# A change to a kernel

A Trainium2 kernel in Tile for eight cores. Each change is traced through the code before it is run; then its result is given, and at the end why.

## The inputs

From the reference program:

~~~python
D_MODEL = 1024
BATCH = 1
SEQ = 1024
DEPTH = 1
HEAD_DIM = 64
NA_HEADS = 8
NA_WIDTH = NA_HEADS * HEAD_DIM
NA_KR_MAX = 8
NA_KC = 16
GRID_W = 64
WG_HEADS = 8
WG_KV_HEADS = 2
WG_WIDTH = WG_HEADS * HEAD_DIM
WG_KV_WIDTH = WG_KV_HEADS * HEAD_DIM
WINDOW = 128
WG_BLOCK = 128
N_EXPERTS = 16
EC_CAPACITY_FACTOR = 2
D_FF = 2048
IN_SPLITS = (NA_WIDTH, NA_WIDTH, NA_WIDTH, WG_WIDTH, WG_KV_WIDTH, WG_KV_WIDTH, D_MODEL, D_MODEL)
IN_WIDTH = sum(IN_SPLITS)
LN_EPS = 1e-5
DN_ALPHA = (2 * DEPTH) ** 0.25
DN_BETA = (8 * DEPTH) ** -0.25
NEG_INF = -1e30
kernel_name = "hybrid_natten_wgqa_ecmoe_deepnorm"
_drawn_inputs = setup_float32
def setup_float32(seed: int = 0) -> dict:
    key = jax.random.key(0)
    ks = jax.random.split(key, 17)
    f = jnp.float32
    nrm = lambda k, shape, s: jax.random.normal(k, shape, f) * s
    L = DEPTH
    return {
        "x": nrm(ks[0], (BATCH, SEQ, D_MODEL), 1.0),
        "w_in": nrm(ks[1], (L, D_MODEL, IN_WIDTH), D_MODEL ** -0.5),
        "b_in": nrm(ks[2], (L, IN_WIDTH), 0.01),
        "rpb": nrm(ks[3], (L, NA_HEADS, 2 * NA_KR_MAX - 1, 2 * NA_KC - 1), 0.02),
        "sink": nrm(ks[4], (L, WG_HEADS), 0.5),
        "w_branch_a": nrm(ks[5], (L, NA_WIDTH, D_MODEL), DN_BETA * NA_WIDTH ** -0.5),
        "w_branch_b": nrm(ks[6], (L, WG_WIDTH, D_MODEL), DN_BETA * WG_WIDTH ** -0.5),
        "w_out": nrm(ks[7], (L, D_MODEL, D_MODEL), DN_BETA * D_MODEL ** -0.5),
        "ln1_g": 1.0 + nrm(ks[8], (L, D_MODEL), 0.02),
        "ln1_b": nrm(ks[9], (L, D_MODEL), 0.01),
        "w_router": nrm(ks[10], (L, D_MODEL, N_EXPERTS), D_MODEL ** -0.5),
        "w_gate": nrm(ks[11], (L, N_EXPERTS, D_MODEL, D_FF), D_MODEL ** -0.5),
        "w_up": nrm(ks[12], (L, N_EXPERTS, D_MODEL, D_FF), D_MODEL ** -0.5),
        "w_down": nrm(ks[13], (L, N_EXPERTS, D_FF, D_MODEL), DN_BETA * D_FF ** -0.5),
        "ln2_g": 1.0 + nrm(ks[14], (L, D_MODEL), 0.02),
        "ln2_b": nrm(ks[15], (L, D_MODEL), 0.01),
    }
def setup_float32(seed=0):
    import zlib
    import numpy as np
    out = dict(_drawn_inputs(seed))
    spreads = {}
    factors = {'b_in': 8.0,
     'rpb': 43.795,
     'sink': 8.0,
     'ln1_g': 2.751,
     'ln1_b': 5.488,
     'ln2_g': 8.262,
     'ln2_b': 16.474}
    for name, (base, spread) in spreads.items():
        noise = np.random.default_rng([zlib.crc32(name.encode()), seed]).standard_normal(out[name].shape)
        drawn = base * np.exp(spread * noise) if base else spread * noise
        out[name] = __import__('jax').numpy.asarray(drawn.astype(out[name].dtype))
    for name, factor in factors.items():
        out[name] = (out[name] * factor).astype(out[name].dtype)
    return out
def setup_inputs():
    return {k: jnp.asarray(v).astype(jnp.bfloat16) for k, v in setup_float32(0).items()}
~~~

## The kernel

This version passes the check below. Lines that stand in the diff are not repeated here, as marked.

~~~python
import numpy as np
import ml_dtypes
from concourse import mybir
import concourse.bass as bass
from concourse.kernels.custom_comms import mesh
BF = mybir.dt.bfloat16
F32 = mybir.dt.float32
I32 = mybir.dt.int32
Op = mybir.AluOpType
Act = mybir.ActivationFunctionType
X = mybir.AxisListType.X
G8 = [list(range(8))]
NEG = -1e30
ALPHA = 2.0 ** 0.25
KS = [0, 8, 24, 32]
def input_shard_spec():
    A = ("core_a", "core_b", "hbm")
    return {
        "w_gate": (None, A, None, None),
        "w_up": (None, A, None, None),
        "w_down": (None, A, None, None),
# ... lines 22 to 42 stand in the diff
    d = np.abs(s - q).astype(np.float32)
    out = np.zeros((8, 128, 384), np.float32)
    for h in range(8):
        out[h] = np.where(d <= 128, -(2.0 ** -(h + 1)) * d, NEG)
    return out
# ... lines 48 to 56 stand in the diff
    c_idx = nc.inline_tensor((1023 - tok).astype(np.int32).reshape(128, 16), name="c_idx")
# ... lines 58 to 64 stand in the diff
    def close(cm):
        cm.__exit__(None, None, None)
    psum_cm = tc.psum_pool(name="ps", bufs=1)
    ps = psum_cm.__enter__()
    def mm_tile(shape=(128, 512), dt=F32, name="mm"):
        return ps.tile(list(shape), dt, name=name, tag="mm", bufs=4)
    def tr_tile(shape=(128, 1024), dt=BF, name="tr"):
        return ps.tile(list(shape), dt, name=name, tag="tr", bufs=2)
    def acc_tile(shape=(128, 512), dt=F32, name="acc"):
        return ps.tile(list(shape), dt, name=name, tag="acc", bufs=2)
    flip = [0]
    def evac(o, i):
        flip[0] ^= 1
        if flip[0]:
# ... lines 79 to 148 stand in the diff
    for e in range(2):
        for j in range(4):
            for n in ("w_gate", "w_up"):
                pieces.append((e, n, j, ins[n][0, e].rearrange("(k p) f -> p k f", p=128)[:, :, 512 * j:512 * (j + 1)]))
        for j in range(4):
            pieces.append((e, "w_down", j, ins["w_down"][0, e].rearrange("(c p) f -> p c f", p=128)[:, 4 * j:4 * (j + 1), :]))
    W = {}
    def load_piece(i, pool, tag):
        e, n, j, src = pieces[i]
        shp = [128, 8, 512] if n != "w_down" else [128, 4, 1024]
        wt = pool.tile(shp, BF, name=f"w{i}", tag=tag)
        h = shp[1] // 2
# ... lines 161 to 276 stand in the diff
        load_piece(i, R2, f"s{i}")
    mixT = B.tile([128, 8, 128], BF, name="mixT")
    for c4 in range(2):
        pa, pb = mm_tile(), mm_tile()
        for c in range(4):
            cc = c4 * 4 + c
            for h in range(8):
                nc.tensor.matmul(pa[:, c * 128:(c + 1) * 128], wab[0:64, h, cc * 128:(cc + 1) * 128], rec[0:64, h, :],
# ... lines 285 to 324 stand in the diff
    nm = B.tile([128, 1], F32, name="nm")
    nc.vector.tensor_reduce(nm[:], pl[:, 0:16], X, Op.max, negate=True)
    aff = B.tile([128, 16], F32, name="aff")
    rsum = B.tile([128, 1], F32, name="rsum")
    nc.scalar.activation(aff[:], pl[:, 0:16], Act.Exp, bias=nm[:], scale=1.0, accum_out=rsum[:])
    rinv = B.tile([128, 1], F32, name="rinv")
    nc.vector.reciprocal(rinv[:], rsum[:])
    nc.vector.tensor_scalar(aff[:], aff[:], rinv[:], None, Op.mult)
    af = P.tile([128, 8, 2], F32, name="af")
    mesh.tile_mesh_alltoall_device(tc, af[:], aff[:].rearrange("p (s f) -> p s f", s=8), replica_groups=G8)
    close(cmB)
    cmL, L = open_pool(name="late", side="right", bufs=1, reuse_waits="tile")
    xall = L.tile([128, 8, 1024], BF, name="xall")
    mesh.tile_mesh_allgather_device(tc, xall[:], x1b[:], "R p f -> S p R f", replica_groups=G8)
    aff16 = af[:].rearrange("p a b -> p (a b)")
    key = P.tile([128, 16], F32, name="key")
    nc.vector.tensor_scalar(key[:], aff16, 1e-30, None, Op.add)
    ki = key[:].bitcast(I32)
    nc.vector.tensor_scalar(ki, ki, -1024, None, Op.bitwise_and)
    nc.vector.tensor_tensor(ki, ki, idx[:], Op.bitwise_or)
    def split3(src, nm):
        a3 = P.tile([128, 3, 16], BF, name=f"a3{nm}")
        r1 = P.tile([128, 16], F32, name=f"r1{nm}")
        r2 = P.tile([128, 16], F32, name=f"r2{nm}")
        nc.vector.tensor_copy(a3[:, 0, :], src)
        nc.vector.tensor_tensor(r1[:], src, a3[:, 0, :], Op.subtract)
        nc.vector.tensor_copy(a3[:, 1, :], r1[:])
        nc.vector.tensor_tensor(r2[:], r1[:], a3[:, 1, :], Op.subtract)
        nc.vector.tensor_copy(a3[:, 2, :], r2[:])
        return a3
    k3 = split3(key[:], "k")
    pt = tr_tile()
# ... lines 357 to 362 stand in the diff
            pm = mm_tile()
            for q in range(4):
                i = (hf * 4 + q) * 2 + e
# ... lines 366 to 388 stand in the diff
                kk = k4 * 4 + k
                for j in range(8):
                    nc.tensor.matmul(pm[:, k * 128:(k + 1) * 128], xall[:, j, kk * 128:(kk + 1) * 128], oh[:, j, e, :],
# ... lines 392 to 399 stand in the diff
            nc.tensor.matmul(pg[:, 0:3], oh[:, j, e, :], g3[:, :, 2 * j + e], start=(j == 0), stop=(j == 7))
        nc.vector.tensor_reduce(gate[:, e:e + 1], pg[:, 0:3], X, Op.add)
        pt = tr_tile()
# ... lines 403 to 409 stand in the diff
    ohA = M.tile([128, 8, 2, 128], BF, name="ohA")
    mesh.tile_mesh_alltoall_device(tc, ohA[:].rearrange("p r e f -> p r (e f)"), ohT[:].rearrange("p r e f -> p r (e f)"),
                                   replica_groups=G8)
# ... lines 413 to 420 stand in the diff
            pg, pu = mm_tile(), mm_tile()
            wg_, wu_ = W[(e, "w_gate", j)], W[(e, "w_up", j)]
            for c in range(4):
                for k in range(8):
                    nc.tensor.matmul(pg[:, c * 128:(c + 1) * 128], wg_[:, k, c * 128:(c + 1) * 128], xinT[:, k, e, :],
                                     start=(k == 0), stop=(k == 7))
            for c in range(4):
                for k in range(8):
                    nc.tensor.matmul(pu[:, c * 128:(c + 1) * 128], wu_[:, k, c * 128:(c + 1) * 128], xinT[:, k, e, :],
                                     start=(k == 0), stop=(k == 7))
            tg = M.tile([128, 512], BF, name="tg", tag="tg", bufs=2)
# ... lines 432 to 459 stand in the diff
~~~

## The check

Each version is built for the chip and then run in the instruction-level simulator with its race detector on. The run must end, and the outputs must be finite and agree with the reference within bounds. A version can fail by a data race, a semaphore race, a deadlock, NaN or inf, wrong values, a read of memory that it has not written, or a refusal by the build. The simulator fills memory that was never written with NaN and refuses most reads of bytes that still belong to an earlier tile. Tile gives a tile its slot at its first write; tiles of one tag take their slots in the order in which the code first writes them, while other ready work may be reordered; a deadlock over slots is found when the kernel is built. The race detector takes semaphore waits and drains, with what follows from them, as order. Queue order serves between TensorE's matmuls and transposes, except in the row-tile case below; on another engine it does not order a compute instruction's write after an earlier compute instruction's read, whatever the distance. It also counts as data races, when nothing orders them, two engines on one PSUM bank and 32-partition quadrant, reads included; two matmuls from different row tiles of one tiling mode into one bank and quadrant; and two Pool instructions in which different Q7 cores both read or both write the same 16 partitions, the cores being counted from each operand's start partition. A wait on an engine's compute instruction covers its earlier compute instructions. Most reads of SBUF or PSUM bytes last written under another tensor's name are refused, padding included.

## Change 1, to the kernel above

~~~diff
--- before.py
+++ after.py
@@ -22,21 +22,23 @@
     }
 def _bf(a):
     return np.ascontiguousarray(a).astype(ml_dtypes.bfloat16)
-def _na_mask():
-    m = np.full((128, 8, 12, 32), NEG, np.float32)
-    for h in range(2):
-        for w in range(4):
-            for rr in range(8):
-                for cc in range(16):
-                    r = 8 * h + 7 - rr
-                    c = 16 * w + 15 - cc
-                    r0 = min(max(r - 4, 0), 8)
-                    c0 = min(max(c - 8, 0), 48)
-                    kr = 4 * h + np.arange(12)
-                    kc = KS[w] + np.arange(32)
-                    ok = ((kr >= r0) & (kr < r0 + 8))[:, None] & ((kc >= c0) & (kc < c0 + 16))[None]
-                    m[rr * 16 + cc, h * 4 + w][ok] = 0.0
-    return m.reshape(128, 8 * 384)
+def _na_masks():
+    row = np.full((128, 2, 12), NEG, np.float32)
+    col = np.full((128, 4, 32), NEG, np.float32)
+    for rr in range(8):
+        for cc in range(16):
+            q = rr * 16 + cc
+            for h in range(2):
+                r = 8 * h + 7 - rr
+                r0 = min(max(r - 4, 0), 8)
+                kr = 4 * h + np.arange(12)
+                row[q, h][(kr >= r0) & (kr < r0 + 8)] = 0.0
+            for w in range(4):
+                c = 16 * w + 15 - cc
+                c0 = min(max(c - 8, 0), 48)
+                kc = KS[w] + np.arange(32)
+                col[q, w][(kc >= c0) & (kc < c0 + 16)] = 0.0
+    return np.concatenate([row.reshape(128, 24), col.reshape(128, 128)], 1)
 def _wg_bias():
     q = np.arange(128)[:, None]
     s = np.arange(384)[None] - 128
@@ -48,9 +50,8 @@
 def kernel(tc, ins, outs):
     nc = tc.nc
     out = outs[0]
-    eye = np.eye(128)
-    c_ident = nc.inline_tensor(_bf(np.concatenate([eye, eye[::-1]], 1)), name="c_ident")
-    c_mask = nc.inline_tensor(_bf(_na_mask()), name="c_mask")
+    c_ident = nc.inline_tensor(_bf(np.eye(128)), name="c_ident")
+    c_mask = nc.inline_tensor(_bf(_na_masks()), name="c_mask")
     c_wgb = nc.inline_tensor(_bf(_wg_bias()), name="c_wgb")
     c_iota = nc.inline_tensor(_bf(np.tile(np.arange(128.0)[None], (128, 1))), name="c_iota")
     tok = np.arange(128)[:, None, None] + 128 * np.arange(8)[None, :, None] + np.zeros((1, 1, 2))
@@ -58,7 +59,6 @@
     sel = (np.arange(48)[:, None] % 16 == np.arange(16)[None]).astype(np.float32)
     c_sel = nc.inline_tensor(_bf(sel), name="c_sel")
     rtab_d = nc.dram_tensor("rtab", (24, 64), BF, kind="Internal")
-    pools = []
     def open_pool(**kw):
         cm = tc.sbuf_pool(**kw)
         return cm, cm.__enter__()
@@ -79,70 +79,76 @@
             nc.vector.tensor_copy(o, i)
         else:
             nc.scalar.copy(o, i)
+    fl = lambda a: a.rearrange("p a b -> p (a b)")
     cmP, P = open_pool(name="persist", bufs=1)
     cmR1, R1 = open_pool(name="ring1", bufs=1)
     cmB, B = open_pool(name="poolB", side="right", bufs=1)
     cmA, A = open_pool(name="poolA", bufs=1)
     pid = nc.sync.partition_id()
+    gpid = nc.gpsimd.partition_id()
     xv = ins["x"][0].rearrange("(t p) d -> t p d", p=128)
+    wv = ins["w_in"][0].rearrange("(k p) c -> p k c", p=128)
+    bv = ins["b_in"][0].rearrange("(c o) -> c o", o=1)
+    ident_t = P.tile([128, 128], BF, name="ident")
+    ident = ident_t[:]
+    grow = A.tile([1, 4, 1024], BF, name="grow")
+    rt = A.tile([24, 64], BF, name="rt")
+    nc.gpsimd.memset(rt[:], 0.0)
+    nc.gpsimd.dma_start(out=rt[4:19, 16:47], in_=ins["rpb"][0, bass.ds(gpid, 1)].rearrange("o i j -> (o i) j"))
+    nc.scalar.dma_start(out=ident, in_=c_ident[:, :])
+    for i, n in enumerate(["ln1_g", "ln1_b", "ln2_g", "ln2_b"]):
+        nc.scalar.dma_start(out=grow[:, i, :], in_=ins[n][0:1, :])
     xs = []
+    for t in range(8):
+        xt = A.tile([128, 1024], BF, name=f"x{t}", tag="x", bufs=7)
+        (nc.scalar if t % 2 else nc.sync).dma_start(out=xt[:], in_=xv[t])
+        xs.append(xt)
     wqk = A.tile([128, 8, 384], BF, name="wqk")
-    wv = ins["w_in"][0].rearrange("(k p) c -> p k c", p=128)
-    ident2 = P.tile([128, 256], BF, name="ident2")
-    nc.scalar.dma_start(out=ident2[:], in_=c_ident[:, :])
-    ident, jrev = ident2[:, 0:128], ident2[:, 128:256]
-    for t in range(8):
-        xt = A.tile([128, 1024], BF, name=f"x{t}")
-        (nc.sync if t % 2 else nc.scalar).dma_start(out=xt[:], in_=xv[t])
-        xs.append(xt)
+    wg = A.tile([128, 8, 256], BF, name="wg")
+    bcol = A.tile([128, 3], BF, name="bcol")
+    bgc = A.tile([128, 2], BF, name="bgc")
     kvh = pid // 4
     offs = [pid * 64, pid * 64 + 1536, pid * 64 + 512, kvh * 64 + 2048, pid * 64 + 1024, kvh * 64 + 2176]
     for i, o in enumerate(offs):
         nc.sync.dma_start(out=wqk[:, :, i * 64:(i + 1) * 64], in_=wv[:, :, bass.ds(o, 64)])
-    bcol = A.tile([128, 3], BF, name="bcol")
-    bv = ins["b_in"][0].rearrange("(c o) -> c o", o=1)
-    for i, o in enumerate(offs):
-        nc.sync.dma_start(out=bcol[64 * (i % 2):64 * (i % 2) + 64, i // 2:i // 2 + 1], in_=bv[bass.ds(o, 64), :])
-    rt = A.tile([24, 64], BF, name="rt")
-    nc.vector.memset(rt[:], 0.0)
-    nc.sync.dma_start(out=rt[4:19, 16:47], in_=ins["rpb"][0, bass.ds(pid, 1)].rearrange("o i j -> (o i) j"))
-    nc.sync.dma_start(out=rtab_d[:, :], in_=rt[:])
+    nc.gpsimd.dma_start(out=rtab_d[:, :], in_=rt[:])
     gsk = A.tile([128, 1024], BF, name="gsk")
     for r in range(8):
         src = bass.AP(rtab_d, r * 64, [[1, 16], [1, 1008]])
-        nc.sync.dma_start(out=gsk[r * 16:(r + 1) * 16, 0:1008], in_=src)
-    nmask = A.tile([128, 8, 12, 32], BF, name="nmask")
-    nc.scalar.dma_start(out=nmask[:].rearrange("p a b c -> p (a b c)"), in_=c_mask[:, :])
-    wgb = A.tile([128, 385 + 257], BF, name="wgb")
-    nc.sync.dma_start(out=wgb[:, 0:384], in_=c_wgb[bass.ds(pid, 1)].rearrange("o p k -> (o p) k"))
+        nc.gpsimd.dma_start(out=gsk[r * 16:(r + 1) * 16, 0:1008], in_=src)
+    for i, o in enumerate(offs):
+        nc.sync.dma_start(out=bcol[64 * (i % 2):64 * (i % 2) + 64, i // 2:i // 2 + 1], in_=bv[bass.ds(o, 64), :])
+    for i in range(2):
+        nc.sync.dma_start(out=bgc[:, i:i + 1], in_=bv[bass.ds(pid * 128 + 2304 + 1024 * i, 128), :])
+    nmask = A.tile([128, 152], BF, name="nmask")
+    nc.scalar.dma_start(out=nmask[:], in_=c_mask[:, :])
+    wgb = A.tile([128, 384], BF, name="wgb")
+    nc.sync.dma_start(out=wgb[:], in_=c_wgb[bass.ds(pid, 1)].rearrange("o p k -> (o p) k"))
     skc = A.tile([128, 1], BF, name="skc")
     nc.sync.dma_start(out=skc[:], in_=ins["sink"][0:1, bass.ds(pid, 1)].broadcast_to([128, 1]))
+    for i in range(2):
+        nc.sync.dma_start(out=wg[:, :, i * 128:(i + 1) * 128], in_=wv[:, :, bass.ds(pid * 128 + 2304 + 1024 * i, 128)])
     xo = B.tile([128, 1024], BF, name="xo")
     nc.sync.dma_start(out=xo[:], in_=ins["x"][0, bass.ds(pid * 128, 128), :])
-    wgt = B.tile([128, 8, 2048], BF, name="wgt")
+    wab = B.tile([128, 8, 1024], BF, name="wab")
+    for k in range(0, 8, 4):
+        nc.sync.dma_start(out=wab[0:64, k:k + 4], in_=ins["w_branch_a"][0].rearrange("(h p) d -> p h d", p=64)[:, k:k + 4])
+        nc.sync.dma_start(out=wab[64:128, k:k + 4], in_=ins["w_branch_b"][0].rearrange("(h p) d -> p h d", p=64)[:, k:k + 4])
+    wo = B.tile([128, 8, 1024], BF, name="wo")
     for k in range(0, 8, 2):
-        nc.sync.dma_start(out=wgt[:, k:k + 2, :], in_=wv[:, k:k + 2, 2304:4352])
-    wab = B.tile([128, 8, 1024], BF, name="wab")
-    nc.sync.dma_start(out=wab[0:64], in_=ins["w_branch_a"][0].rearrange("(h p) d -> p h d", p=64))
-    nc.sync.dma_start(out=wab[64:128], in_=ins["w_branch_b"][0].rearrange("(h p) d -> p h d", p=64))
-    wo = B.tile([128, 8, 1024], BF, name="wo")
-    for k in range(0, 8, 4):
-        nc.sync.dma_start(out=wo[:, k:k + 4, :], in_=ins["w_out"][0].rearrange("(k p) d -> p k d", p=128)[:, k:k + 4, :])
-    brow = B.tile([1, 2048], BF, name="brow")
-    nc.scalar.dma_start(out=brow[:], in_=ins["b_in"][0:1, 2304:4352])
+        nc.sync.dma_start(out=wo[:, k:k + 2, :], in_=ins["w_out"][0].rearrange("(k p) d -> p k d", p=128)[:, k:k + 2, :])
     wr = B.tile([128, 8, 16], BF, name="wr")
-    nc.scalar.dma_start(out=wr[:], in_=ins["w_router"][0].rearrange("(k p) e -> p k e", p=128))
-    gb = P.tile([128, 4, 1024], BF, name="gb")
-    for i, n in enumerate(["ln1_g", "ln1_b", "ln2_g", "ln2_b"]):
-        nc.scalar.dma_start(out=gb[:, i, :], in_=ins[n][0:1, :].broadcast_to([128, 1024]))
+    nc.sync.dma_start(out=wr[:], in_=ins["w_router"][0].rearrange("(k p) e -> p k e", p=128))
     iota = P.tile([128, 128], BF, name="iota")
-    nc.scalar.dma_start(out=iota[:], in_=c_iota[:, :])
+    nc.sync.dma_start(out=iota[:], in_=c_iota[:, :])
     idx = P.tile([128, 16], I32, name="idx")
-    nc.scalar.dma_start(out=idx[:], in_=c_idx[:, :])
+    nc.sync.dma_start(out=idx[:], in_=c_idx[:, :])
     sel48 = P.tile([48, 16], BF, name="sel48")
-    nc.scalar.dma_start(out=sel48[:], in_=c_sel[:, :])
+    nc.sync.dma_start(out=sel48[:], in_=c_sel[:, :])
     ones = P.tile([128, 128], BF, name="ones")
     nc.vector.memset(ones[:], 1.0)
+    mhalfc = P.tile([128, 1], BF, name="mhalfc")
+    nc.vector.memset(mhalfc[:], -0.5)
     mhalf = P.tile([128, 1], F32, name="mhalf")
     nc.vector.memset(mhalf[:], -0.5)
     pieces = []
@@ -161,116 +167,144 @@
         nc.sync.dma_start(out=wt[:, 0:h, :], in_=src[:, 0:h, :])
         nc.sync.dma_start(out=wt[:, h:, :], in_=src[:, h:, :])
         W[(e, n, j)] = wt
-    N1, N2 = 2, 9
+    N1, N2 = 4, 11
     for i in range(N1):
         load_piece(i, R1, f"s{i}")
+    gb = P.tile([128, 4, 1024], BF, name="gb")
+    for i in range(4):
+        for hf in range(2):
+            pm = mm_tile()
+            nc.tensor.matmul(pm[:], ones[0:1, :], grow[0:1, i, hf * 512:(hf + 1) * 512], start=True, stop=True)
+            evac(gb[:, i, hf * 512:(hf + 1) * 512], pm[:])
     bna = A.tile([128, 8, 12, 32], BF, name="bna")
+    g2 = A.tile([128, 2, 12, 48], BF, name="g2")
     gv = gsk[:].rearrange("p (i j) -> p i j", j=64)
-    for t in range(8):
-        h, w = t // 4, t % 4
+    for h in range(2):
         i0 = 4 * (1 - h)
-        j0 = 16 + KS[w] - 16 * w
-        nrow = 12
-        nc.gpsimd.tensor_tensor(bna[:, t], gv[:, i0:i0 + nrow, j0:j0 + 32], nmask[:, t], Op.add)
-    nc.gpsimd.tensor_copy(wgb[:, 384:385], skc[:])
-    nc.gpsimd.tensor_copy(wgb[:, 385:641], wgb[:, 0:256])
-    nc.gpsimd.tensor_copy(wgb[:, 641:642], skc[:])
+        nc.gpsimd.tensor_tensor(g2[:, h, :, 0:48], gv[:, i0:i0 + 12, 0:48],
+                                nmask[:, 12 * h:12 * h + 12].unsqueeze(2).broadcast_to([128, 12, 48]), Op.add)
+        for w in range(4):
+            j0 = 16 + KS[w] - 16 * w
+            eng = nc.gpsimd if w % 2 else nc.vector
+            eng.tensor_tensor(bna[:, 4 * h + w], g2[:, h, :, j0:j0 + 32],
+                              nmask[:, 24 + 32 * w:56 + 32 * w].unsqueeze(1).broadcast_to([128, 12, 32]), Op.add)
+    nsk = A.tile([128, 1], F32, name="nsk")
+    nc.vector.tensor_scalar(nsk[:], skc[:], -1.0, None, Op.mult)
+    SW = [A.tile([128, 385], F32, name=f"sw{i}") for i in range(3)]
+    for i in range(3):
+        nc.vector.tensor_copy(SW[i][:, 0:1], nsk[:])
     xT = A.tile([128, 8, 1024], BF, name="xT")
-    for t in range(8):
-        pt = tr_tile()
-        for k in range(8):
-            nc.tensor.transpose(pt[:, k * 128:(k + 1) * 128], xs[t][:, k * 128:(k + 1) * 128], ident)
-        evac(xT[:, :, t * 128:(t + 1) * 128], pt[:].rearrange("p (k c) -> p k c", k=8))
-    qkv = A.tile([128, 3, 1024], BF, name="qkv")
+    kT_ = A.tile([128, 1024], BF, name="kT_")
+    qwg = A.tile([128, 1024], BF, name="qwg")
+    vwT = A.tile([128, 1024], BF, name="vwT")
+    vnT = A.tile([64, 4, 16, 32], BF, name="vnT")
     qna = A.tile([64, 8, 8, 16], BF, name="qna")
+    vwg = A.tile([128, 8, 64], BF, name="vwg")
+    vna = A.tile([128, 4, 4, 64], BF, name="vna")
     for hf in range(2):
+        for t in range(4 * hf, 4 * hf + 4):
+            pt = tr_tile()
+            for k in range(8):
+                nc.tensor.transpose(pt[:, k * 128:(k + 1) * 128], xs[t][:, k * 128:(k + 1) * 128], ident)
+            evac(xT[:, :, t * 128:(t + 1) * 128], pt[:].rearrange("p (k c) -> p k c", k=8))
+        s = slice(hf * 512, (hf + 1) * 512)
         for g in range(3):
             pm = mm_tile()
             for k in range(8):
-                nc.tensor.matmul(pm[:], wqk[:, k, g * 128:(g + 1) * 128], xT[:, k, hf * 512:(hf + 1) * 512],
-                                 start=(k == 0), stop=(k == 7))
+                nc.tensor.matmul(pm[:], wqk[:, k, g * 128:(g + 1) * 128], xT[:, k, s], start=(k == 0), stop=(k == 7))
             if g == 0:
-                nc.vector.tensor_scalar(qna[:, hf * 4:hf * 4 + 4].rearrange("p w r c -> p r w c"),
-                                        pm[0:64].rearrange("p (r w c) -> p r w c", r=8, w=4),
-                                        bcol[0:64, 0:1], 0.125, Op.add, Op.mult)
-                nc.vector.tensor_scalar(qkv[64:128, 0, hf * 512:(hf + 1) * 512], pm[64:128], bcol[64:128, 0:1], 0.125,
-                                        Op.add, Op.mult)
+                for w in range(4):
+                    nc.vector.tensor_scalar(qna[:, hf * 4 + w, ::-1, ::-1],
+                                            pm[0:64].rearrange("p (r w c) -> p r w c", r=8, w=4)[:, :, w, :],
+                                            bcol[0:64, 0:1], 0.125, Op.add, Op.mult)
+                nc.vector.tensor_scalar(qwg[64:128, s], pm[64:128], bcol[64:128, 0:1], 0.125, Op.add, Op.mult)
+            elif g == 1:
+                nc.scalar.activation(kT_[:, s], pm[:], Act.Identity, bias=bcol[:, 1:2], scale=1.0)
             else:
-                nc.vector.tensor_scalar(qkv[:, g, hf * 512:(hf + 1) * 512], pm[:], bcol[:, g:g + 1], None, Op.add)
-    QT, KT, VT = qkv[:, 0, :], qkv[:, 1, :], qkv[:, 2, :]
-    vwg = A.tile([128, 8, 64], BF, name="vwg")
-    pt = tr_tile()
-    for n in range(8):
-        nc.tensor.transpose(pt[:, n * 64:(n + 1) * 64], VT[64:128, n * 128:(n + 1) * 128], ident[64:128, 64:128])
-    nc.vector.tensor_copy(vwg[:].rearrange("p a b -> p (a b)"), pt[:, 0:512])
-    vna = A.tile([128, 16, 64], BF, name="vna")
-    VTg = VT.rearrange("p (r c) -> p r c", c=64)
-    KTg = KT.rearrange("p (r c) -> p r c", c=64)
-    pt = tr_tile()
-    for g in range(4):
+                nc.vector.tensor_scalar(vwT[64:128, s], pm[64:128], bcol[64:128, 2:3], None, Op.add)
+                pv = pm[0:64].rearrange("p (r c) -> p r c", c=64)
+                for w in range(4):
+                    o_ = vnT[:, w, 8 * hf:8 * hf + 8, :]
+                    i_ = pv[:, :, KS[w]:KS[w] + 32]
+                    if w % 2:
+                        nc.scalar.activation(o_, i_, Act.Identity, bias=bcol[0:64, 2:3], scale=1.0)
+                    else:
+                        nc.vector.tensor_scalar(o_, i_, bcol[0:64, 2:3], None, Op.add)
+        pt = tr_tile()
+        for n in range(4):
+            nc.tensor.transpose(pt[:, n * 64:(n + 1) * 64], vwT[64:128, s][:, n * 128:(n + 1) * 128], ident[64:128, 64:128])
         for w in range(4):
-            c = g * 4 + w
-            vst = A.tile([64, 128], BF, name="vst", tag="vst", bufs=4)
-            nc.gpsimd.tensor_copy(vst[:].rearrange("p (a b) -> p a b", a=4), VTg[0:64, 4 * g:4 * g + 4, KS[w]:KS[w] + 32])
-            nc.tensor.transpose(pt[:, c * 64:(c + 1) * 64], vst[:], ident[0:64, 0:64])
-    nc.vector.tensor_copy(vna[:].rearrange("p a b -> p (a b)"), pt[:])
+            for g in range(2):
+                c = 4 + 2 * w + g
+                nc.tensor.transpose(pt[:, c * 64:(c + 1) * 64],
+                                    vnT[:, w, 8 * hf + 4 * g:8 * hf + 4 * g + 4, :].rearrange("p a b -> p (a b)"),
+                                    ident[0:64, 0:64])
+        nc.vector.tensor_copy(fl(vwg[:, 4 * hf:4 * hf + 4]), pt[:, 0:256])
+        nc.scalar.copy(vna[:, :, 2 * hf:2 * hf + 2, :], pt[:, 256:768].rearrange("p (w g d) -> p w g d", w=4, g=2))
+    KTg = kT_[:].rearrange("p (r c) -> p r c", c=64)
     yT = A.tile([128, 1024], BF, name="yT")
     yTg = yT[:].rearrange("p (r c) -> p r c", c=64)
-    def softmax_pv(S, ncol, nkey, vlist, po, dst):
+    def softmax_pT(S, bias, Sx, nkey, sink):
         negm = A.tile([128, 1], F32, name="negm", tag="negm", bufs=4)
-        nc.vector.tensor_reduce(negm[:], S, X, Op.max, negate=True)
+        o = 1 if sink else 0
+        nc.vector.tensor_tensor_reduce(Sx[:, o:o + nkey], S, bias, -1.0, nsk[:] if sink else 3.0e38, Op.add, Op.min, negm[:])
         pr = A.tile([128, 385], BF, name="pr", tag="pr", bufs=4)
         rs = A.tile([128, 1], F32, name="rs", tag="rs", bufs=4)
-        nc.scalar.activation(pr[:, 0:ncol], S, Act.Exp, bias=negm[:], scale=1.0, accum_out=rs[:])
+        nc.scalar.activation(pr[:, 0:o + nkey], Sx[:, 0:o + nkey], Act.Exp, bias=negm[:], scale=-1.0, accum_out=rs[:])
+        dg = A.tile([128, 128], BF, name="dg", tag="dg", bufs=4)
         ri = A.tile([128, 1], F32, name="ri", tag="ri", bufs=4)
         nc.vector.reciprocal(ri[:], rs[:])
-        nc.vector.tensor_scalar(pr[:, 0:nkey], pr[:, 0:nkey], ri[:], None, Op.mult)
-        ptt = tr_tile()
+        nc.gpsimd.tensor_scalar(dg[:], ident, ri[:], None, Op.mult)
+        ptt = mm_tile()
         for j in range(nkey // 128):
-            nc.tensor.transpose(ptt[:, j * 128:(j + 1) * 128], pr[:, j * 128:(j + 1) * 128], ident)
+            nc.tensor.matmul(ptt[:, j * 128:(j + 1) * 128], pr[:, o + j * 128:o + (j + 1) * 128], dg[:], start=True, stop=True)
         pT = A.tile([128, 384], BF, name="pT", tag="pT", bufs=4)
-        nc.scalar.copy(pT[:, 0:nkey], ptt[:, 0:nkey])
-        acc = acc_tile()
-        for j in range(nkey // 128):
-            nc.tensor.matmul(acc[po:po + 64, 0:128], vlist[j], pT[:, j * 128:(j + 1) * 128],
-                             start=(j == 0), stop=(j == nkey // 128 - 1))
-        nc.vector.tensor_copy(dst, acc[po:po + 64, 0:128] if po else acc[0:64, 0:128].rearrange("p (r c) -> p r c", c=16))
-    for t in range(8):
-        n = t
-        lo, hi = max(n - 1, 0), min(n + 1, 7)
-        nkey = (hi - lo + 1) * 128
-        S = mm_tile()
-        bs = wgb[:, 0:385] if n not in (0, 7) else (wgb[:, 128:385] if n == 0 else wgb[:, 385:642])
-        nc.tensor.matmul(S[:, 0:nkey + 1], ident, bs, start=True, stop=False)
-        nc.tensor.matmul(S[:, 0:nkey], QT[64:128, n * 128:(n + 1) * 128], KT[64:128, lo * 128:lo * 128 + nkey],
-                         start=False, stop=True)
-        softmax_pv(S[:, 0:nkey + 1], nkey + 1, nkey, [vwg[:, b, :] for b in range(lo, hi + 1)], 64,
-                   yT[64:128, n * 128:(n + 1) * 128])
-        h, w = t // 4, t % 4
-        S = mm_tile()
-        nc.tensor.matmul(S[:, 0:384], jrev, bna[:, t].rearrange("p a b -> p (a b)"), start=True, stop=False)
-        nc.tensor.matmul(S[:, 0:384].rearrange("p (a b) -> p a b", b=32), qna[:, t].rearrange("p r c -> p (r c)"),
-                         KTg[0:64, 4 * h:4 * h + 12, KS[w]:KS[w] + 32], start=False, stop=True)
-        softmax_pv(S[:, 0:384], 384, 384, [vna[:, (h + j) * 4 + w, :] for j in range(3)], 0,
-                   yTg[0:64, 8 * h:8 * h + 8, 16 * w:16 * w + 16])
+        evac(pT[:, 0:nkey], ptt[:, 0:nkey])
+        return pT
+    th = A.tile([128, 8, 2, 128], BF, name="th")
+    thR = B.tile([128, 8, 2, 128], BF, name="thR")
+    def gate_block(g, hf):
+        pm = tr_tile((128, 512), F32)
+        for k in range(8):
+            nc.tensor.matmul(pm[:], wg[:, k, g * 128:(g + 1) * 128], xT[:, k, hf * 512:(hf + 1) * 512],
+                             start=(k == 0), stop=(k == 7))
+        nc.scalar.activation(th[:, 4 * hf:4 * hf + 4, g, :], pm[:].rearrange("p (a b) -> p a b", a=4), Act.Tanh,
+                             bias=bgh[:, g:g + 1], scale=0.5)
+    bgh = A.tile([128, 2], F32, name="bgh")
+    nc.vector.tensor_scalar(bgh[:], bgc[:], 0.5, None, Op.mult)
+    for h in range(2):
+        accN, accW = acc_tile(), acc_tile()
+        for w in range(4):
+            n = 4 * h + w
+            lo, hi = max(n - 1, 0), min(n + 1, 7)
+            nkey = (hi - lo + 1) * 128
+            b0 = 128 if n == 0 else 0
+            SN, S = mm_tile(), mm_tile()
+            nc.tensor.matmul(SN[:, 0:384].rearrange("p (a b) -> p a b", b=32), qna[:, n].rearrange("p r c -> p (r c)"),
+                             KTg[0:64, 4 * h:4 * h + 12, KS[w]:KS[w] + 32], start=True, stop=True)
+            nc.tensor.matmul(S[:, 0:nkey], qwg[64:128, n * 128:(n + 1) * 128], kT_[64:128, lo * 128:lo * 128 + nkey],
+                             start=True, stop=True)
+            SNx = A.tile([128, 384], F32, name="snx", tag="snx", bufs=3)
+            pN = softmax_pT(SN[:, 0:384], bna[:, n].rearrange("p a b -> p (a b)"), SNx, 384, False)
+            pW = softmax_pT(S[:, 0:nkey], wgb[:, b0:b0 + nkey], SW[n % 3], nkey, True)
+            for j in range(3):
+                nc.tensor.matmul(accN[0:64, w * 128:(w + 1) * 128], vna[:, w, h + j, :], pN[:, j * 128:(j + 1) * 128],
+                                 start=(j == 0), stop=(j == 2))
+            for j in range(nkey // 128):
+                nc.tensor.matmul(accW[64:128, w * 128:(w + 1) * 128], vwg[:, lo + j, :], pW[:, j * 128:(j + 1) * 128],
+                                 start=(j == 0), stop=(j == nkey // 128 - 1))
+            if w % 2 == 1 and h == 0:
+                gate_block(0, w // 2)
+                gate_block(1, w // 2)
+        for w in range(4):
+            nc.vector.tensor_copy(yTg[0:64, 8 * h:8 * h + 8, 16 * w:16 * w + 16],
+                                  accN[0:64, w * 128:(w + 1) * 128].rearrange("p (r c) -> p r c", c=16)[:, ::-1, ::-1])
+        nc.scalar.copy(yT[64:128, h * 512:(h + 1) * 512], accW[64:128, :])
+        if h == 0:
+            mesh.tile_mesh_alltoall_device(tc, thR[:].rearrange("p r g f -> p r (g f)"),
+                                           th[:].rearrange("p r g f -> p r (g f)"), replica_groups=G8)
     rec = B.tile([128, 8, 128], BF, name="rec")
     mesh.tile_mesh_alltoall_device(tc, rec[:], yT[:].rearrange("p (s f) -> p s f", s=8), replica_groups=G8)
-    xoT = B.tile([128, 8, 128], BF, name="xoT")
-    pt = tr_tile()
-    for k in range(8):
-        nc.tensor.transpose(pt[:, k * 128:(k + 1) * 128], xo[:, k * 128:(k + 1) * 128], ident)
-    nc.vector.tensor_copy(xoT[:].rearrange("p a b -> p (a b)"), pt[:])
-    th = B.tile([128, 16, 128], BF, name="th")
-    for c4 in range(4):
-        pm = mm_tile()
-        for c in range(4):
-            cc = c4 * 4 + c
-            for k in range(8):
-                nc.tensor.matmul(pm[:, c * 128:(c + 1) * 128], wgt[:, k, cc * 128:(cc + 1) * 128], xoT[:, k, :],
-                                 start=(k == 0), stop=False)
-            nc.tensor.matmul(pm[:, c * 128:(c + 1) * 128], brow[0:1, cc * 128:(cc + 1) * 128], ones[0:1, :],
-                             start=False, stop=True)
-        nc.scalar.activation(th[:, c4 * 4:c4 * 4 + 4, :].rearrange("p a b -> p (a b)"), pm[:], Act.Tanh, scale=0.5)
     close(cmA)
     cmR2, R2 = open_pool(name="ring2", bufs=1, reuse_waits="tile")
     for i in range(N1, N1 + N2):
@@ -285,40 +319,43 @@
                                  start=(h == 0), stop=(h == 7))
                 nc.tensor.matmul(pb[:, c * 128:(c + 1) * 128], wab[64:128, h, cc * 128:(cc + 1) * 128], rec[64:128, h, :],
                                  start=(h == 0), stop=(h == 7))
-        ta = B.tile([128, 512], BF, name="ta", tag="ta", bufs=2)
-        tb = B.tile([128, 512], BF, name="tb", tag="tb", bufs=2)
-        fl = lambda a: a.rearrange("p a b -> p (a b)")
-        nc.vector.scalar_tensor_tensor(ta[:], fl(th[:, c4 * 4:c4 * 4 + 4, :]), 1.0, pa[:], Op.add, Op.mult)
-        nc.vector.scalar_tensor_tensor(tb[:], fl(th[:, 8 + c4 * 4:8 + c4 * 4 + 4, :]), 1.0, pb[:], Op.add, Op.mult)
-        nc.vector.tensor_tensor(fl(mixT[:, c4 * 4:c4 * 4 + 4, :]), ta[:], tb[:], Op.add)
+        ta = B.tile([128, 4, 128], BF, name="ta", tag="ta", bufs=2)
+        tb = B.tile([128, 4, 128], BF, name="tb", tag="tb", bufs=2)
+        v4 = lambda a: a[:].rearrange("p (a b) -> p a b", a=4)
+        nc.vector.scalar_tensor_tensor(ta[:], thR[:, c4 * 4:c4 * 4 + 4, 0, :], 1.0, v4(pa), Op.add, Op.mult)
+        nc.vector.scalar_tensor_tensor(tb[:], thR[:, c4 * 4:c4 * 4 + 4, 1, :], 1.0, v4(pb), Op.add, Op.mult)
+        nc.vector.tensor_tensor(mixT[:, c4 * 4:c4 * 4 + 4, :], ta[:], tb[:], Op.add)
     res = B.tile([128, 1024], F32, name="res")
-    st = B.tile([128, 2, 6], F32, name="st")
-    for hf in range(2):
+    st = B.tile([128, 4, 6], F32, name="st")
+    for hf in range(4):
+        s = slice(hf * 256, (hf + 1) * 256)
         py = acc_tile()
         for k in range(8):
-            nc.tensor.matmul(py[:], mixT[:, k, :], wo[:, k, hf * 512:(hf + 1) * 512], start=(k == 0), stop=(k == 7))
-        nc.vector.scalar_tensor_tensor(res[:, hf * 512:(hf + 1) * 512], xo[:, hf * 512:(hf + 1) * 512], 2.0 * ALPHA, py[:],
-                                       Op.mult, Op.add)
-        nc.vector.bn_stats(st[:, hf, :], res[:, hf * 512:(hf + 1) * 512])
-    def ln(pool, src, stats, eps, gi, dst, nm):
+            nc.tensor.matmul(py[:, 0:256], mixT[:, k, :], wo[:, k, s], start=(k == 0), stop=(k == 7))
+        nc.vector.scalar_tensor_tensor(res[:, s], xo[:, s], 2.0 * ALPHA, py[:, 0:256], Op.mult, Op.add)
+        nc.vector.bn_stats(st[:, hf, :], res[:, s])
+    def ln(pool, src, stats, eps, gi, dst, nm, done=None):
         mv = pool.tile([128, 2], F32, name=f"mv{nm}")
         nc.vector.bn_aggr(mv[:], stats)
         ve = pool.tile([128, 1], F32, name=f"ve{nm}")
         nc.vector.tensor_scalar(ve[:], mv[:, 1:2], eps, None, Op.add)
         rstd = pool.tile([128, 1], F32, name=f"rstd{nm}")
         nc.gpsimd.tensor_tensor(rstd[:], ve[:], mhalf[:], Op.pow)
-        for hf in range(2):
-            s = slice(hf * 512, (hf + 1) * 512)
-            nc.vector.tensor_scalar(src[:, s], src[:, s], mv[:, 0:1], rstd[:], Op.subtract, Op.mult)
-            nc.vector.tensor_tensor(src[:, s], src[:, s], gb[:, gi, s], Op.mult)
-            nc.vector.tensor_tensor(dst[:, s], src[:, s], gb[:, gi + 1, s], Op.add)
+        sl = [slice(0, 512), slice(512, 1024)]
+        for s in sl:
+            nc.vector.scalar_tensor_tensor(src[:, s], src[:, s], mv[:, 0:1], gb[:, gi, s], Op.subtract, Op.mult)
+        for i, s in enumerate(sl):
+            nc.vector.scalar_tensor_tensor(dst(i), src[:, s], rstd[:], gb[:, gi + 1, s], Op.mult, Op.add)
+            if done:
+                done(i)
     x1b = P.tile([128, 1024], BF, name="x1b")
-    ln(B, res, st[:].rearrange("p a b -> p (a b)"), 4e-5, 0, x1b, "1")
+    ln(B, res, fl(st[:]), 4e-5, 0, lambda i: x1b[:, 512 * i:512 * i + 512], "1")
     x1T = B.tile([128, 8, 128], BF, name="x1T")
     pt = tr_tile()
     for k in range(8):
         nc.tensor.transpose(pt[:, k * 128:(k + 1) * 128], x1b[:, k * 128:(k + 1) * 128], ident)
-    nc.vector.tensor_copy(x1T[:].rearrange("p a b -> p (a b)"), pt[:])
+    nc.vector.tensor_copy(fl(x1T[:, 0:4]), pt[:, 0:512])
+    nc.scalar.copy(fl(x1T[:, 4:8]), pt[:, 512:1024])
     pl = acc_tile()
     for k in range(8):
         nc.tensor.matmul(pl[:, 0:16], x1T[:, k, :], wr[:, k, :], start=(k == 0), stop=(k == 7))
@@ -357,6 +394,8 @@
     nc.tensor.transpose(pt[0:48, 0:128], k3[:].rearrange("p a b -> p (a b)"), ident)
     kT = P.tile([48, 128], BF, name="kT")
     nc.vector.tensor_copy(kT[:], pt[0:48, 0:128])
+    nkey = P.tile([128, 16], F32, name="nkey")
+    nc.vector.tensor_scalar(nkey[:], key[:], -1.0, None, Op.mult)
     krow = L.tile([128, 2, 1024], F32, name="krow")
     for e in range(2):
         for hf in range(2):
@@ -366,23 +405,35 @@
                 nc.tensor.matmul(pm[:, q * 128:(q + 1) * 128], sel48[:, i:i + 1].broadcast_to([48, 128]), kT[:],
                                  start=True, stop=True)
             evac(krow[:, e, hf * 512:(hf + 1) * 512], pm[:])
+    ACT_T, POOL_T = (2, 4, 6), (0,)
+    radj = P.tile([128, 8], F32, name="radj")
+    for t in range(8):
+        nc.gpsimd.memset(radj[:, t:t + 1], 64.0 * len(ACT_T) - (0.5 if t in ACT_T else 0.0))
     oh = P.tile([128, 8, 2, 128], BF, name="oh")
+    xinT = P.tile([128, 8, 2, 128], BF, name="xinT")
+    gate = P.tile([128, 2], F32, name="gate")
+    ghalf = P.tile([128, 2], F32, name="ghalf")
+    ohT = P.tile([128, 8, 2, 128], BF, name="ohT")
+    g3 = None
     for e in range(2):
         cs = []
         for t in range(8):
             ct = L.tile([128, 1024], BF, name=f"c{e}_{t}")
-            nc.vector.tensor_scalar(ct[:], krow[:, e, :], key[:, 2 * t + e:2 * t + e + 1], None, Op.is_lt)
+            sc = slice(2 * t + e, 2 * t + e + 1)
+            if t in ACT_T:
+                nc.scalar.activation(ct[:], krow[:, e, :], Act.Sign, bias=nkey[:, sc], scale=1.0)
+            else:
+                (nc.gpsimd if t in POOL_T else nc.vector).tensor_scalar(ct[:], krow[:, e, :], key[:, sc], None, Op.is_lt)
             cs.append(ct)
         pr = acc_tile()
         for j in range(8):
             for t in range(8):
-                nc.tensor.matmul(pr[:, j:j + 1], cs[t][:, j * 128:(j + 1) * 128], ones[:, 0:1], start=(t == 0), stop=(t == 7))
+                nc.tensor.matmul(pr[:, j:j + 1], cs[t][:, j * 128:(j + 1) * 128],
+                                 mhalfc[:] if t in ACT_T else ones[:, 0:1], start=(t == 0), stop=(t == 7))
         rank = P.tile([128, 8], F32, name=f"rank{e}")
-        nc.vector.tensor_copy(rank[:], pr[:, 0:8])
+        nc.vector.tensor_tensor(rank[:], pr[:, 0:8], radj[:], Op.add)
         for j in range(8):
             nc.vector.tensor_scalar(oh[:, j, e, :], iota[:], rank[:, j:j + 1], None, Op.is_equal)
-    xinT = P.tile([128, 8, 2, 128], BF, name="xinT")
-    for e in range(2):
         for k4 in range(2):
             pm = mm_tile()
             for k in range(4):
@@ -392,8 +443,6 @@
                                      start=(j == 0), stop=(j == 7))
             evac(xinT[:, k4 * 4:k4 * 4 + 4, e, :], pm[:].rearrange("p (a b) -> p a b", a=4))
     g3 = split3(aff16, "g")
-    gate = P.tile([128, 2], F32, name="gate")
-    ohT = P.tile([128, 8, 2, 128], BF, name="ohT")
     for e in range(2):
         pg = acc_tile()
         for j in range(8):
@@ -403,7 +452,6 @@
         for j in range(8):
             nc.tensor.transpose(pt[:, j * 128:(j + 1) * 128], oh[:, j, e, :], ident)
         nc.vector.tensor_copy(ohT[:, :, e, :], pt[:].rearrange("p (a b) -> p a b", a=8))
-    ghalf = P.tile([128, 2], F32, name="ghalf")
     nc.vector.tensor_scalar(ghalf[:], gate[:], 0.5, None, Op.mult)
     close(cmL)
     cmM, M = open_pool(name="moe", side="right", bufs=1, reuse_waits="tile")
@@ -413,8 +461,9 @@
     for i in range(N1 + N2, 24):
         s = i % (N1 + N2)
         load_piece(i, R1 if s < N1 else R2, f"s{s}")
-    oe = M.tile([128, 2, 1024], BF, name="oe")
-    oall = [M.tile([128, 8, 1024], BF, name=f"oall{e}") for e in range(2)]
+    oe = M.tile([128, 2, 2, 512], BF, name="oe")
+    oall = {}
+    pc = [None, None]
     for e in range(2):
         hT = M.tile([128, 16, 128], BF, name="hT", tag="hT", bufs=2)
         for j in range(4):
@@ -432,28 +481,34 @@
             nc.scalar.activation(tg[:], pg[:], Act.Tanh, scale=0.5)
             sg = M.tile([128, 512], BF, name="sg", tag="sg", bufs=2)
             nc.vector.scalar_tensor_tensor(sg[:], tg[:], 1.0, pg[:], Op.add, Op.mult)
-            nc.vector.tensor_tensor(hT[:, 4 * j:4 * j + 4, :].rearrange("p a b -> p (a b)"), sg[:], pu[:], Op.mult)
+            nc.vector.tensor_tensor(fl(hT[:, 4 * j:4 * j + 4, :]), sg[:], pu[:], Op.mult)
+        if e == 1:
+            for hf in range(2):
+                pc[hf] = tr_tile((128, 512), F32)
+                for r in range(8):
+                    nc.tensor.matmul(pc[hf][:], ohA[:, r, 0, :], oall[(0, hf)][:, r, :], start=(r == 0), stop=False)
         for hf in range(2):
             po = acc_tile()
             for c in range(16):
                 nc.tensor.matmul(po[:], hT[:, c, :], W[(e, "w_down", c // 4)][:, c % 4, hf * 512:(hf + 1) * 512],
                                  start=(c == 0), stop=(c == 15))
-            nc.scalar.activation(oe[:, e, hf * 512:(hf + 1) * 512], po[:], Act.Copy, scale=ghalf[:, e:e + 1])
-        mesh.tile_mesh_allgather_device(tc, oall[e][:], oe[:, e, :], "R p f -> S p R f", replica_groups=G8)
+            nc.scalar.activation(oe[:, e, hf, :], po[:], Act.Copy, scale=ghalf[:, e:e + 1])
+            oall[(e, hf)] = M.tile([128, 8, 512], BF, name=f"oall{e}{hf}", tag=f"oall{e}{hf}")
+            mesh.tile_mesh_allgather_device(tc, oall[(e, hf)][:], oe[:, e, hf, :], "R p f -> S p R f", replica_groups=G8)
     r2 = M.tile([128, 1024], F32, name="r2")
     st2 = M.tile([128, 2, 6], F32, name="st2")
     for hf in range(2):
         s = slice(hf * 512, (hf + 1) * 512)
-        pc = acc_tile()
-        for e in range(2):
-            for r in range(8):
-                nc.tensor.matmul(pc[:], ohA[:, r, e, :], oall[e][:, r, s], start=(e == 0 and r == 0), stop=(e == 1 and r == 7))
-        nc.vector.scalar_tensor_tensor(r2[:, s], x1b[:, s], ALPHA, pc[:], Op.mult, Op.add)
+        for r in range(8):
+            nc.tensor.matmul(pc[hf][:], ohA[:, r, 1, :], oall[(1, hf)][:, r, :], start=False, stop=(r == 7))
+        nc.vector.scalar_tensor_tensor(r2[:, s], x1b[:, s], ALPHA, pc[hf][:], Op.mult, Op.add)
         nc.vector.bn_stats(st2[:, hf, :], r2[:, s])
-    ob = M.tile([128, 1024], BF, name="ob")
-    ln(M, r2, st2[:].rearrange("p a b -> p (a b)"), 1e-5, 2, ob, "2")
-    fin = M.tile([128, 8, 1024], BF, name="fin")
-    mesh.tile_mesh_allgather_device(tc, fin[:], ob[:], "R p f -> S p R f", replica_groups=G8)
-    nc.scalar.dma_start(out=out[0].rearrange("(r p) d -> p r d", p=128), in_=fin[:])
+    ob = [M.tile([128, 512], BF, name=f"ob{i}") for i in range(2)]
+    ov = out[0].rearrange("(r p) d -> p r d", p=128)
+    def send(i):
+        fin = M.tile([128, 8, 512], BF, name=f"fin{i}", tag=f"oall0{i}")
+        mesh.tile_mesh_allgather_device(tc, fin[:], ob[i][:], "R p f -> S p R f", replica_groups=G8)
+        nc.scalar.dma_start(out=ov[:, :, 512 * i:512 * i + 512], in_=fin[:])
+    ln(M, r2, fl(st2[:]), 1e-5, 2, lambda i: ob[i][:], "2", send)
     for c in (cmM, cmR2, cmR1, cmP, psum_cm):
         close(c)
~~~

### Trace

1. The hunks in order.
- `_na_masks`: row and column masks [128,152] replace the full mask; the reversed identity goes.
- Loads: `grow` [1,4,1024], `rt` moved to gpsimd, `x` tag with `bufs=7`, new `wg`, `bgc`, narrower `wgb`.
- `N1, N2 = 4, 11`; `gb` built by ones-matmuls in tag mm; `g2`, `bna`, `nsk`, `SW`.
- QKV by halves: `kT_`, `qwg`, `vwT`, `vnT`, `qna`; both V transposes now go into one `pt` of tag tr.
- Softmax: `tensor_tensor_reduce`, `dg`, `ptt` in tag mm; `accN`, `accW` in tag acc; gate blocks in tag tr; an all-to-all of `th`.
- Mix, `ln`, router: quarters, fused ops, a `done` callback.
- Ranking: Sign on ScalarE, `radj`, `mhalfc`. MoE: `pc` in tag tr, four `oall`, `fin` on the `oall0{i}` tags.

2. Space, in bytes per partition, padded to 32. P: `gb` 8192, `oh`, `xinT`, `ohT` 12288, `x1b` 2048, and the small ones (constants 928, af/key/nkey/radj/gate/ghalf/rank 352, two split3 448, kT 256) = 24512. R1: 4 × 8192 = 32768. A: grow 8192, rt 128, x 14336, wqk 6144, wg 4096, gsk 2048, nmask 320, wgb 768, bna 6144, g2 2304, SW 3 × 1568 = 4704, xT 16384, kT_/qwg/vwT 6144, vnT 4096, qna 2048, vwg 1024, vna 2048, yT 2048, pr 3200, dg 1024, pT 3072, th 4096, snx 4608, columns about 544: 99520. B: xo 2048, wab and wo 32768, wr 256, thR 4096, rec and mixT 4096, ta/tb 4096, res 4096, x1T 2048, small 352 = 53856. The sum is 210656, against about 208 KiB. It fits by about 2,200 as far as the printed tiles go; space inside the mesh calls is not printed.

3. Later space. P + R1 + R2 = 24512 + 32768 + 90112 = 147392. L adds xall 16384, krow 8192, sixteen `ct` 32768: 204736. M adds about 59.5 KB: near 206950. Both are below the limit.

4. Does `bufs=7` lock up? x7 takes the slot of x0, released by the eight transposes of x0. Those need `ident` (a load in front of x7 on the scalar queue) and a tr bank. The `gb` matmuls in front use four mm banks emptied by alternating `evac`, half of them on ScalarE, whose queue also issues x7. None of these evacuations depends on x7, so the scheduler can place them as ready work while x7 lacks a slot. No dependency cycle appears.

5. `gb`: `ones[0:1, :]` [1,128] times `grow[0:1, ...]` [1,512], K=1, one bank; both operands start at partition 0. Each tile gets a single matmul, so row tiles do not meet there.

6. Mask and bias reads. `gv` columns 0..47 with rows up to 15 touch at most 15·64+47 = 1007, inside the loaded 0:1008. `j0` is 16, 8, 8, 0, so `j0+32` is at most 48, what `g2` wrote. NEG added twice is -2e30, finite.

7. V transposes, half hf=0. One tile: `pt = tr_tile()`, [128,1024] BF = 2048 bytes, one bank. First trips n=0..3: `nc.tensor.transpose(pt[:, n * 64:(n + 1) * 64], vwT[64:128, s]..., ident[64:128, 64:128])`. The operands lie on partitions 64–127: K=64, row tile at 64, output all 128 partitions, columns 0:256. Next trips c=4..11: `vnT[:, w, ...]` of a [64, ...] tile with `ident[0:64, 0:64]`: K=64, row tile at 0, output all 128 partitions, columns 256:768 of the same bank. Both have 64 rows by 128 columns, so one tiling mode.

8. Are the two groups ordered by anything but the TensorE queue? The vwT group waits on VectorE's `vwT` write; the vnT group on VectorE (w even) and ScalarE (w odd) writes of `vnT`. Those writers read `pm`, the g=2 projection, and not `pt`. A TensorE wait on them therefore implies only the projection's completion, not that of transposes n=0..3. The first reader of `pt` is `nc.vector.tensor_copy(fl(vwg[:, 4 * hf:4 * hf + 4]), pt[:, 0:256])`, issued after all twelve in code order; no vnT transpose waits for it unless by some same-bank rule with the reader, and then c=11, say, would still have to precede n=0..3 or follow a read of them.

9. Could Tile serialize it? The Trainium skill's PSUM page states that different row tiles may not access one bank at the same time and that software must order them, with silent wrong sums or an error otherwise. Tile gives two TensorE instructions queue order only, which does not suffice across row tiles. Disjoint columns do not help, since the rule is by bank and quadrant. The removed code used a `pt` for `VT[64:128]` and another for `vst`, so this meeting is new. Trip n=3 (row 64, columns 192:256) and trip c=4 (row 0, columns 256:320) are the nearest pair. It recurs at hf=1.

10. The same question for attention. SN comes from `qna` at rows 0–63, S from `qwg[64:128]` at rows 64–127, but in two mm tiles. accN and accW take K=128 matmuls. `pa` and `pb` likewise are separate tiles. These stay clear of it.

11. Softmax values. `tensor_tensor_reduce` writes -(S+bias) and its running minimum, seeded with -sink where `sink` is set; Exp with `scale=-1.0` and that minimum as bias gives exp(s - max). Only one input is in PSUM. Column 0 of `SW` holds -sink from `nsk`. `pr.T @ dg` is the normalised transpose. Both reversals of q and of the output use the same `::-1, ::-1`.

12. MoE tail. The two `pc` tiles hold both tr slots from e=1 to the end and no tr tile follows. Each accumulates in its own bank, `start=(r == 0)` at the first and `stop=(r == 7)` at the last. `fin` reuses `oall0{i}` after its e=0 matmuls and is wholly written by the gather before the store reads it.

13. Weighing. Space is close but fits, and no slot cycle shows. The row-tile meeting of steps 7 to 9 stands in both halves, rests on no schedule accident, and lies early in the run. The forecast is a data race: two TensorE row tiles writing one PSUM bank and quadrant, in the merged V transposes.

Verdict before the run: it fails with a data race (chance of passing: 8 in 100).

### Result

The version failed with a data race.

~~~text
concourse.bass_interp.WorkerRaceCondition: Worker process crashed during simulation: 1 (exit code 1), 2 (exit code 1), 3 (exit code 1), 4 (exit code 1), 5 (exit code 1), 6 (exit code 1), 7 (exit code 1), 8 (exit code 1)
Worker 1 raised bass_rust.PsumBankConflict: PSUM bank conflict (core 0): PE WRITE(tr_344) and the earlier PE WRITE(tr_344) both use PSUM bank 5, partitions 0-31, and nothing orders them: the earlier instruction is PE instruction #136 and engine PE is only synchronized with PE instructions through #128. PSUM collision: two Tensor Engine matmuls from different row tiles (stationary operands at SBUF partitions 64 and 0, tiling mode 64x128) write the same PSUM bank quadrant (partitions 0-127 and 0-127) without ordering. The PE array runs different row tiles of one tiling mode concurrently; on trn2 [cut]
Prior Instruction I-348 :  PE Matmult out=[dt.bfloat16@tr_344_set+192:[[1024, 128], [1, 64]]] in=[dt.bfloat16@ident_113_set+8256:[[128, 64], [1, 64]], dt.bfloat16@vwT_261_set+65920:[[1024, 64], [1, 128]]] start_tensor_calc=True stop_tensor_calc=True is_transpose=True tile_size=(64, 128) tile_position=(64, 0) ldweights=False  layer=timed_kernel
Current Instruction I-349 :  PE Matmult out=[dt.bfloat16@tr_344_set+256:[[1024, 128], [1, 64]]] in=[dt.bfloat16@ident_113_set:[[128, 64], [1, 64]], dt.bfloat16@vnT_262_set:[[2048, 64], [1, 128]]] start_tensor_calc=True stop_tensor_calc=True is_transpose=True tile_size=(64, 128) tile_position=(0, 0) ldweights=False  layer=timed_kernel
Prior Instruction Traceback:
File "kernel.py", line 235, in kernel
nc.tensor.transpose(pt[:, n * 64:(n + 1) * 64], vwT[64:128, s][:, n * 128:(n + 1) * 128], ident[64:128, 64:128])
~~~

## Trying a fix

Steps 7 to 9 found this. In the message tr_344 is the shared `pt`. I-348 writes it at +192 from row tile (64, 0), which is n=3. I-349 writes it at +256 from (0, 0), which is c=4. PE is synchronized only through #128, before #136. Each row group needs its own PSUM tile.

~~~diff
--- before.py
+++ after.py
@@ -234,12 +234,13 @@
         for n in range(4):
             nc.tensor.transpose(pt[:, n * 64:(n + 1) * 64], vwT[64:128, s][:, n * 128:(n + 1) * 128], ident[64:128, 64:128])
+        nc.vector.tensor_copy(fl(vwg[:, 4 * hf:4 * hf + 4]), pt[:, 0:256])
+        pt = tr_tile()
         for w in range(4):
             for g in range(2):
-                c = 4 + 2 * w + g
+                c = 2 * w + g
                 nc.tensor.transpose(pt[:, c * 64:(c + 1) * 64],
                                     vnT[:, w, 8 * hf + 4 * g:8 * hf + 4 * g + 4, :].rearrange("p a b -> p (a b)"),
                                     ident[0:64, 0:64])
-        nc.vector.tensor_copy(fl(vwg[:, 4 * hf:4 * hf + 4]), pt[:, 0:256])
-        nc.scalar.copy(vna[:, :, 2 * hf:2 * hf + 2, :], pt[:, 256:768].rearrange("p (w g d) -> p w g d", w=4, g=2))
+        nc.scalar.copy(vna[:, :, 2 * hf:2 * hf + 2, :], pt[:, 0:512].rearrange("p (w g d) -> p w g d", w=4, g=2))
     KTg = kT_[:].rearrange("p (r c) -> p r c", c=64)
     yT = A.tile([128, 1024], BF, name="yT")
~~~

The two row groups now write two live tr tiles, so two banks; a later tile in either slot waits for the copy that reads the earlier one, and that copy waits for its transposes. PSUM stays at 4 + 2 + 2 banks and SBUF does not change. Columns 0:256 and 0:512 match the copies. The tr tiles form no visible slot cycle. The main risk is a later fault, in softmax, ranking or the collectives, that this early stop hid. Chance of passing: 74 in 100.

The patched version passed the check.

The run confirms that separate `tr` tiles for the two row groups remove the conflict in both halves, and that the hidden faults the forecast feared do not show in the simulator; the patched version was not run on a chip. The patch cures the fault. It gives up the shared V tile of the change: each half takes one more `tr` tile. No other printed place needs the same mending.

## Why change 1 failed

The rule that decides the case stands in the Trainium skill's PSUM page: different row tiles may not access one bank at once, and software must order them. Before the change two separate `tr_tile()` calls kept the groups in different banks. On a chip the failing version would be exposed: the page measured a collision error, or silently wrong sums at 1-2 columns, for such matmul writes; these bf16 transposes were not run there.

The trace in hindsight. The forecast was right. Steps 7 to 9 decided it and hold: they found one bank written from row tiles 64 and 0, asked what orders the groups, and saw that the `vnT` waits imply "only the projection's completion". The pass of the patched version shows that the tiles fit, though not each sum of steps 2 and 3. It also settles the values of step 11 for the simulator, since the patch leaves those lines unchanged; the slot question of step 4 was settled already when change 1 was built. Until then step 11 rested on a reading of the argument order of `tensor_tensor_reduce`.

To carry over. When a change merges matmuls or transposes into one PSUM tile, compare the start partitions of their SBUF operands: different row tiles of one tiling mode whose outputs share a bank and a 32-partition quadrant need separate banks, or a wait or an explicit drain between them, even on disjoint columns.
